# A change to a kernel

A Trainium2 kernel in Tile. Each change is traced through the code before it is run; then its result is given, and at the end why.

## The inputs

From the reference program:

~~~python
D_MODEL = 2048
BATCH = 1
SEQ = 256
DEPTH = 1
MLA_HEADS = 8
MLA_Q_RANK = 512
MLA_KV_RANK = 512
MLA_NOPE = 128
MLA_ROPE = 64
MLA_V = 128
ROPE_THETA = 10000.0
FOX_HEADS = 8
FOX_HEAD_DIM = 128
MIX_WIDTH = MLA_HEADS * MLA_V + FOX_HEADS * FOX_HEAD_DIM
Q_BLOCK = 128
OFF_CQ = 0
OFF_CKV = OFF_CQ + MLA_Q_RANK
OFF_KR = OFF_CKV + MLA_KV_RANK
OFF_FQ = OFF_KR + MLA_ROPE
OFF_FK = OFF_FQ + FOX_HEADS * FOX_HEAD_DIM
OFF_FV = OFF_FK + FOX_HEADS * FOX_HEAD_DIM
OFF_FF = OFF_FV + FOX_HEADS * FOX_HEAD_DIM
IN_WIDTH = OFF_FF + FOX_HEADS
PEER_HEADS = 8
PEER_NKEYS = 128
PEER_EXPERTS = PEER_NKEYS * PEER_NKEYS
PEER_KEY_DIM = 128
PEER_TOPK = 16
PEER_TOKEN_BLOCK = 128
PLE_DIM = 256
ALPHA = (2 * DEPTH) ** 0.25
BETA = (8 * DEPTH) ** -0.25
NORM_EPS = 1e-6
NEG_INF = -1e30
kernel_name = "hybrid_mla_fox_peer_deepnorm"
_drawn_inputs = setup_inputs
def setup_inputs(seed: int = 0) -> dict:
    key = jax.random.key(seed)
    ks = jax.random.split(key, 24)
    f32 = jnp.float32
    def nrm(k, shape, scale):
        return jax.random.normal(k, shape, f32) * scale
    L = DEPTH
    return {
        "x": nrm(ks[0], (BATCH, SEQ, D_MODEL), 1.0),
        "p": nrm(ks[1], (DEPTH, BATCH, SEQ, PLE_DIM), 1.0),
        "positions": jnp.broadcast_to(jnp.arange(SEQ, dtype=jnp.int32)[None, :], (BATCH, SEQ)),
        "w_in": nrm(ks[2], (L, D_MODEL, IN_WIDTH), D_MODEL ** -0.5),
        "b_forget": 1.0 + nrm(ks[3], (L, FOX_HEADS), 0.5),
        "g_q_norm": 1.0 + nrm(ks[4], (L, MLA_Q_RANK), 0.02),
        "w_uq": nrm(ks[5], (L, MLA_Q_RANK, MLA_HEADS * (MLA_NOPE + MLA_ROPE)), MLA_Q_RANK ** -0.5),
        "g_kv_norm": 1.0 + nrm(ks[6], (L, MLA_KV_RANK), 0.02),
        "w_ukv": nrm(ks[7], (L, MLA_KV_RANK, MLA_HEADS * (MLA_NOPE + MLA_V)), MLA_KV_RANK ** -0.5),
        "w_out": nrm(ks[8], (L, MIX_WIDTH, D_MODEL), BETA * MIX_WIDTH ** -0.5),
        "ln1_g": 1.0 + nrm(ks[9], (L, D_MODEL), 0.02),
        "ln1_b": nrm(ks[10], (L, D_MODEL), 0.02),
        "peer_wq": nrm(ks[11], (L, D_MODEL, PEER_HEADS * PEER_KEY_DIM), D_MODEL ** -0.5),
        "peer_keys1": nrm(ks[12], (L, PEER_HEADS, PEER_NKEYS, PEER_KEY_DIM // 2), (PEER_KEY_DIM // 2) ** -0.5),
        "peer_keys2": nrm(ks[13], (L, PEER_HEADS, PEER_NKEYS, PEER_KEY_DIM // 2), (PEER_KEY_DIM // 2) ** -0.5),
        "peer_u": nrm(ks[14], (L, PEER_EXPERTS, D_MODEL), D_MODEL ** -0.5),
        "peer_v": nrm(ks[15], (L, PEER_EXPERTS, D_MODEL), BETA * PEER_HEADS ** -0.5),
        "ple_wgate": nrm(ks[16], (L, D_MODEL, D_MODEL), D_MODEL ** -0.5),
        "ple_wproj": nrm(ks[17], (L, PLE_DIM, D_MODEL), BETA * PLE_DIM ** -0.5),
        "ln2_g": 1.0 + nrm(ks[18], (L, D_MODEL), 0.02),
        "ln2_b": nrm(ks[19], (L, D_MODEL), 0.02),
    }
def setup_inputs(seed=0):
    import zlib
    import numpy as np
    out = dict(_drawn_inputs(seed))
    spreads = {}
    factors = {'g_q_norm': 8.0, 'g_kv_norm': 8.0, 'ln2_g': 2.848, 'ln2_b': 2.912}
    for name, (base, spread) in spreads.items():
        noise = np.random.default_rng([zlib.crc32(name.encode()), seed]).standard_normal(out[name].shape)
        drawn = base * np.exp(spread * noise) if base else spread * noise
        out[name] = __import__('jax').numpy.asarray(drawn.astype(out[name].dtype))
    for name, factor in factors.items():
        out[name] = (out[name] * factor).astype(out[name].dtype)
    return out
~~~

## The kernel

This version passes the check below. Parts that the changes do not touch are left out, as marked.

~~~python
from contextlib import ExitStack
import numpy as np
import concourse.bass as bass
import concourse.tile as tile
from concourse import mybir
from concourse._compat import with_exitstack
F32 = mybir.dt.float32
F32R = mybir.dt.float32r
BF16 = mybir.dt.bfloat16
I32 = mybir.dt.int32
U32 = mybir.dt.uint32
AF = mybir.ActivationFunctionType
OP = mybir.AluOpType
AX = mybir.AxisListType
P = 128
T = 256
D = 2048
KT = D // P
NH = 8
NK = 128
TOPK = 16
ALPHA = 2.0 ** 0.25
EPS = 1e-6
NEG = -1e30
C = 4
NCH = NK // C
# ... lines 27 to 36 left out
def block_kernel(ctx: ExitStack, tc: tile.TileContext, xT, xn, cst, pos, wz, wkf, wfv, wuq, wuk, wuv, wo, wq, wg, wp,
                 pT, keysT, lnrows, ut, vt, out):
    nc = tc.nc
    V, S, G, PE = nc.vector, nc.scalar, nc.gpsimd, nc.tensor
    keep = ctx.enter_context(tc.tile_pool(name="keep", bufs=1))
    stream = ctx.enter_context(tc.tile_pool(name="stream", bufs=1))
    psum = ctx.enter_context(tc.tile_pool(name="psum", bufs=1, space=bass.MemoryType.PSUM))
    dram = ctx.enter_context(tc.tile_pool(name="dram", bufs=1, space=bass.MemoryType.DRAM))
    def bank(tag, name):
        return psum.tile([P, 512], F32, name=name, tag=tag, bufs={"A": 4, "B": 2, "C": 2}[tag])
    def load(src, w=2048):
        r = stream.tile([P, w], F32, name="raw", tag="raw", bufs=3)
        nc.sync.dma_start(r, src)
        return r
    def split(src, lo_eng=None, w=1024):
        hi = stream.tile([P, w], F32R, name="hi", tag="hi", bufs=5)
        lo = stream.tile([P, w], F32R, name="lo", tag="lo", bufs=5)
        S.copy(hi, src)
        (lo_eng or V).tensor_tensor(lo, src, hi.bitcast(F32), op=OP.subtract)
        return hi, lo
    def pieces(src, lo_eng=None):
        r = load(src)
        for i in range(2):
            yield split(r[:, i * 1024:(i + 1) * 1024], lo_eng[i] if isinstance(lo_eng, tuple) else lo_eng)
    def b8(name, shape, dt=F32):
        return keep.tile(shape, dt, name=name, tag="b8", bufs=4)
# ... lines 63 to 70 left out
    acc = keep.tile([P, 2, D], F32, name="acc")
    NHL = [keep.tile([P, KT, 2, T], F32R, name="hl", tag="hl")]
    ph1 = ctx.enter_context(ExitStack())
    p1 = ph1.enter_context(tc.tile_pool(name="p1", bufs=1))
    xhl = NHL[0]
    kfr = stream.tile([P, KT * 72], F32, name="kfr", tag="raw", bufs=3)
    kfw = []
    for g in range(2):
        r = stream.tile([P, 2048], F32, name="raw", tag="raw", bufs=3)
        for q in range(2):
            c = slice((2 * g + q) * 288, (2 * g + q + 1) * 288)
            nc.sync.dma_start(kfr[:, c], wkf[:, c])
            nc.sync.dma_start(r[:, q * 1024:(q + 1) * 1024], xT[g][:, q * 1024:(q + 1) * 1024])
            kfw.append(split(kfr[:, c], w=288))
            rv = r[:, q * 1024:(q + 1) * 1024].rearrange("p (k t) -> p k t", t=T)
            ks = slice(g * 8 + q * 4, g * 8 + q * 4 + 4)
            S.copy(xhl[:, ks, 0], rv)
            V.tensor_tensor(xhl[:, ks, 1], rv, xhl[:, ks, 0].bitcast(F32), op=OP.subtract)
    nc.scalar.dma_start(cs, cst)
    def mm3(ps, whi, wlo, mov, first, last):
        PE.matmul(ps, whi, mov, start=first, stop=False)
        PE.matmul(ps[:, :T], wlo, mov[:, 0], start=False, stop=last)
    def fold(dst, ps, m=P, name="fold"):
        t = stream.tile([P, T], F32, name=name, tag="fold", bufs=4)
        S.copy(t[:m], ps[:m, T:])
        V.tensor_tensor(dst, ps[:m, :T], t[:m], op=OP.add)
    def zblock(src, dst, mov, lo_eng=None):
        ps = bank("A", "zps")
        k = 0
        for hi, lo in pieces(src, lo_eng):
            for j in range(8):
                c = slice(j * P, (j + 1) * P)
                mm3(ps, hi[:, c], lo[:, c], mov[:, k], k == 0, k == KT - 1)
                k += 1
        fold(dst, ps)
    def natural(psl, sts, hi, lo, first, last, n=512):
        nk = len(sts)
        for t in range(2):
            ts = slice(t * P, (t + 1) * P)
            for j in range(nk):
                c = slice(j * n, (j + 1) * n)
                st = sts[j]
                PE.matmul(psl[t], st[:, 0, ts], hi[:, c], start=first and j == 0, stop=False)
                PE.matmul(psl[t], st[:, 0, ts], lo[:, c], start=False, stop=False)
                PE.matmul(psl[t], st[:, 1, ts], hi[:, c], start=False, stop=last and j == nk - 1)
    def head_tile(name):
        return p1.tile([P, T], F32, name=name, tag="heads", bufs=17)
    kf = p1.tile([P, T], F32, name="kf")
    kps = bank("A", "zps")
    for g in range(4):
        hi, lo = kfw[g]
        for j in range(4):
            c = slice(j * 72, (j + 1) * 72)
            k = g * 4 + j
            PE.matmul(kps[:72], hi[:, c], xhl[:, k], start=k == 0, stop=False)
            PE.matmul(kps[:72, :T], lo[:, c], xhl[:, k, 0], start=False, stop=k == KT - 1)
    V.tensor_copy(identb, ident)
    V.tensor_copy(maskb, cc("mask"))
    fold(kf[:72], kps, 72)
    posi = p1.tile([P, T], I32, name="posi", tag="heads", bufs=17)
    nc.scalar.dma_start(posi, bass.AP(tensor=pos.tensor, offset=pos.offset, ap=[[0, P], [1, T]]))
# ... lines 132 to 136 left out
    V.tensor_scalar(ang, ang, cc("freq"), None, op0=OP.mult)
    MAGIC = 12582912.0
    V.tensor_scalar(rt[0], ang, float(1.0 / (2 * np.pi)), MAGIC, op0=OP.mult, op1=OP.add)
    V.tensor_scalar(rt[0], rt[0], MAGIC, None, op0=OP.subtract)
    c1 = 6.28125
    c2 = float(np.float32(np.round((2 * np.pi - c1) * 2 ** 20) / 2 ** 20))
    c3 = float(np.float32(2 * np.pi - c1 - c2))
    for c_ in (c1, c2, c3):
        V.scalar_tensor_tensor(ang, rt[0], -c_, ang, op0=OP.mult, op1=OP.add)
    PI = 3.1415925
    V.tensor_scalar(ang, ang, PI, -PI, op0=OP.min, op1=OP.max)
    S.activation(sinT, ang, AF.Sin)
    S.activation(rt[1], ang, AF.Sin, scale=0.5)
    V.tensor_tensor(rt[1], rt[1], rt[1], op=OP.mult)
    V.tensor_scalar(cosT, rt[1], -2.0, 1.0, op0=OP.mult, op1=OP.add)
    V.tensor_scalar(sinT, sinT, cc("sign"), None, op0=OP.mult)
    def rope(dst, lhs_plain, lhs_swap, src):
        a = bank("C", "rp")
        if lhs_plain is not None:
            PE.matmul(a[:, :T], lhs_plain, src, start=True, stop=True)
        PE.matmul(a[:, T:], lhs_swap, src, start=True, stop=True)
        t = head_tile("rtmp")
        V.tensor_tensor(t, a[:, T:], sinT, op=OP.mult)
        V.tensor_tensor(dst, src if lhs_plain is None else a[:, :T], cosT, op=OP.mult)
        V.tensor_tensor(dst, dst, t, op=OP.add)
# ... lines 162 to 166 left out
    V.tensor_scalar(f[0], kf[F0:F1], cc("bf", F0, F1), None, op0=OP.add)
    V.tensor_scalar(f[1], f[0], -1.0, None, op0=OP.mult)
    V.tensor_tensor(f[1], f[0], f[1], op=OP.min)
    S.activation(f[2], f[1], AF.Exp)
    V.tensor_scalar(f[1], f[2], 1.0, None, op0=OP.add)
    S.activation(f[2], f[1], AF.Ln)
    V.scalar_tensor_tensor(f[1], f[0], 0.0, f[2], op0=OP.min, op1=OP.subtract)
    V.tensor_tensor_scan(f[3], f[1], f[1], 0.0, op0=OP.add, op1=OP.bypass)
    fscale = P ** -0.5
    V.tensor_scalar(f[2], f[3], -1.0 / fscale, None, op0=OP.mult)
    negF = f[2]
    Fq = p1.tile([P, 2, NH], F32, name="Fq")
    fps = bank("C", "fps")
    for t in range(2):
        PE.transpose(fps[:, t * NH:(t + 1) * NH], f[3][:, t * P:(t + 1) * P], ident[F0:F1, F0:F1])
    V.tensor_copy(Fq, fps[:, :2 * NH].rearrange("p (t h) -> p t h", t=2))
    def values(srcs, sts_of):
        v = b8("vals", [P, 2, NH * P])
        for c, plist in enumerate(srcs):
            psl = [bank("A", "nat") for _ in range(2)]
            n = 2 * len(plist)
            i = 0
            for src in plist:
                for hi, lo in pieces(src):
                    natural(psl, sts_of(i), hi, lo, i == 0, i == n - 1)
                    i += 1
            for t in range(2):
                S.copy(v[:, t, c * 512:(c + 1) * 512], psl[t])
# ... lines 195 to 197 left out
    def compressed(blk0, gname):
        hl = b8("chl_" + gname, [P, 4, 2, T], F32R)
        z = [head_tile("cz") for _ in range(4)]
        ms = bank("C", "ms")
        for i in range(4):
            zblock(wz[blk0 + i], z[i], xhl)
            sq = head_tile("sq")
            S.activation(sq, z[i], AF.Square)
            PE.matmul(ms[:, :T], cc("mean"), sq, start=i == 0, stop=i == 3)
        rs = head_tile("rs")
        V.tensor_scalar(rs, ms[:, :T], EPS, None, op0=OP.add)
        S.activation(rs, rs, AF.Sqrt)
        V.reciprocal(rs, rs)
        for i in range(4):
            V.scalar_tensor_tensor(z[i], z[i], cc(gname)[:, i:i + 1], rs, op0=OP.mult, op1=OP.mult)
            S.copy(hl[:, i, 0], z[i])
            V.tensor_tensor(hl[:, i, 1], z[i], hl[:, i, 0].bitcast(F32), op=OP.subtract)
# ... lines 215 to 217 left out
    def attend(h, qT, kT, extra, scale, fcol, v):
        sps = bank("B", "sps")
        pr = p1.tile([P, 384], F32, name="pr", bufs=2)
        st = p1.tile([P, 2, 4], F32, name="st", bufs=2)
        for qb, (c0, n) in enumerate(((0, 128), (128, 256))):
            o = sps[:, c0:c0 + n]
            PE.matmul(o, qT[:, qb * P:(qb + 1) * P], kT[:, :n], start=True, stop=False)
            l, r = extra(qb, n)
            PE.matmul(o, l, r, start=False, stop=False)
            PE.matmul(sps[:, c0 + n - P:c0 + n], identb, maskb, start=False, stop=True)
            m, b, sm = (st[:, qb, i:i + 1] for i in range(3))
            V.reduce_max(m, o, axis=AX.X)
            if fcol is None:
                V.tensor_scalar(b, m, -scale, None, op0=OP.mult)
            else:
                fq_ = fcol[:, qb, h:h + 1]
                V.scalar_tensor_tensor(m, m, scale, fq_, op0=OP.mult, op1=OP.add)
                V.tensor_tensor(b, fq_, m, op=OP.subtract)
            S.activation(pr[:, c0:c0 + n], o, AF.Exp, bias=b, scale=scale, accum_out=sm)
            V.reciprocal(sm, sm)
            V.tensor_scalar(pr[:, c0:c0 + n], pr[:, c0:c0 + n], sm, None, op0=OP.mult)
        tps = bank("C", "tps")
        for i in range(3):
            PE.transpose(tps[:, i * P:(i + 1) * P], pr[:, i * P:(i + 1) * P], ident)
        pt = p1.tile([P, 384], F32, name="pt", bufs=2)
        S.copy(pt, tps[:, :384])
        po = bank("C", "po")
        PE.matmul(po[:, :T], v[:, 0, h * P:(h + 1) * P], pt[:, 0:256], start=True, stop=False)
        PE.matmul(po[:, P:T], v[:, 1, h * P:(h + 1) * P], pt[:, 256:384], start=False, stop=True)
        o = p1.tile([P, 2, T], F32R, name="oT", bufs=12)
        S.copy(o[:, 0], po[:, :T])
        V.tensor_tensor(o[:, 1], po[:, :T], o[:, 0].bitcast(F32), op=OP.subtract)
        return o
    o_fox = []
    for h in range(NH):
        q_, k_ = head_tile("fq"), head_tile("fk")
        zblock(wz[8 + 2 * h], q_, xhl)
        zblock(wz[9 + 2 * h], k_, xhl)
        o_fox.append(attend(
            h, q_, k_, lambda qb, n, h=h: (ident[F0:F1, F0 + h:F0 + h + 1].to_broadcast([8, P]), negF[:, :n]),
            fscale, Fq, fv))
    for t in range(2):
        nc.sync.dma_start(acc[:, t], xn[:, t])
    def up_blocks(srcs, mov, dsts):
        i = 0
        for src in srcs:
            for hi, lo in pieces(src):
                for b in range(2):
                    ps = bank("A", "zps")
                    for k in range(4):
                        c = slice((b * 4 + k) * P, (b * 4 + k + 1) * P)
                        mm3(ps, hi[:, c], lo[:, c], mov[:, k], k == 0, k == 3)
                    fold(dsts[i], ps)
                    i += 1
    qr_raw = [head_tile("qr") for _ in range(4)]
    up_blocks([wuq[2]], cq, qr_raw)
    qr = []
    for i in range(4):
        d_ = head_tile("qrr")
        rope(d_, None, cc("swap"), qr_raw[i])
        qr.append(d_)
    vm = values([[wuv[c]] for c in range(2)], lambda i: [ckv[:, 2 * i + j] for j in range(2)])
    mscale = 192.0 ** -0.5
    def wout_part(c, ktg0, heads, first):
        psl = [bank("A", "nat") for _ in range(2)]
        i = 0
        for g in range(2):
            for hi, lo in pieces(wo[c * 4 + ktg0 + g]):
                natural(psl, [heads[2 * i + j] for j in range(2)], hi, lo, i == 0, i == 3)
                i += 1
        for t in range(2):
            a = acc[:, t, c * 512:(c + 1) * 512]
            if first:
                V.scalar_tensor_tensor(a, a, ALPHA, psl[t], op0=OP.mult, op1=OP.add)
            else:
                V.tensor_tensor(a, a, psl[t], op=OP.add)
    o_mla = []
    for hg in range(2):
        qn = [head_tile("qn") for _ in range(4)]
        kn = [head_tile("kn") for _ in range(4)]
        up_blocks([wuq[hg]], cq, qn)
        up_blocks([wuk[hg]], ckv, kn)
        for j in range(4):
            h = hg * 4 + j
            r0 = 64 * (h % 2)
            o_mla.append(attend(
                h, qn[j], kn[j],
                lambda qb, n, h=h, r0=r0: (qr[h // 2][r0:r0 + 64, qb * P:(qb + 1) * P], kr[r0:r0 + 64, :n]),
                mscale, None, vm))
        for c in (2 * hg, 2 * hg + 1):
            wout_part(c, 2, o_fox, True)
    st1 = keep.tile([P, 2, 4, 6], F32, name="st1")
    for c in range(4):
# ... lines 311 to 330 stand in the diff
        return p2.tile(shape, dt, name=name, tag="tk", bufs=4)
    def c2(name, shape, dt=F32):
        return p2.tile(shape, dt, name=name, tag="c2", bufs=8)
    def c4(name, shape, dt=F32):
        return p2.tile(shape, dt, name=name, tag="c4", bufs=2)
    def ln_stats(stt, t, name):
        mv = keep.tile([P, 2], F32, name=name + "mv", bufs=2)
        V.bn_aggr(mv, stt[:, t])
        V.tensor_scalar(mv[:, 1:2], mv[:, 1:2], EPS, None, op0=OP.add)
# ... lines 340 to 352 stand in the diff
        ht = stream.tile([P, T], F32, name="ht", tag="fold", bufs=4)
# ... lines 354 to 380 stand in the diff
        V.match_replace(tmp, vals[:, 0:8], src, -3e38)
        V.max(vals[:, 8:16], tmp)
        V.max_index(idx[:, 8:16], vals[:, 8:16], tmp)
    tops = []
    for t in range(2):
        tv = p2.tile([P, 2, 3 * P], F32, name="tv", tag="tv", bufs=2)
        tops.append((tv[:, 0, :2 * P].rearrange("p (h i k) -> p h i k", h=NH, i=2),
                     tv[:, 1, :2 * P].bitcast(U32).rearrange("p (h i k) -> p h i k", h=NH, i=2),
                     tv[:, 0, 2 * P:].rearrange("p (h k) -> p h k", h=NH),
                     tv[:, 1, 2 * P:].bitcast(U32).rearrange("p (h k) -> p h k", h=NH)))
    def topk(t, h):
        hv, hi_, cv, ci = tops[t]
        tmp, cand = tk("ttmp", [P, 2 * P]), tk("cand", [P, 256])
        for i in range(2):
            top16(hv[:, h, i], hi_[:, h, i], sc[t][:, h, i * P:(i + 1) * P], tmp[:, i * P:(i + 1) * P])
        V.tensor_tensor(cand.rearrange("p (a b) -> p a b", a=TOPK),
# ... lines 397 to 459 stand in the diff
        cf = tk("cf", [P, 2, NH, TOPK])
        V.tensor_copy(hf, hi_)
# ... lines 462 to 536 stand in the diff
                                        ap=[[NK * TG, P], [P * NK * TG, T // TG], [1, C * TG]]))
        return gb
    def gated(c, j, gb):
        ga = gel.pop(c * C + j)
        gv = ga.rearrange("p (g t) -> p g t", t=TG)
        V.tensor_tensor(gv, gv, gb[:, :, j], op=OP.mult)
        at = c2("act", [P, 2, T], F32R)
        S.copy(at[:, 0], ga)
        V.tensor_tensor(at[:, 1], ga, at[:, 0].bitcast(F32), op=OP.subtract)
        acts[c, j] = at
    st2 = keep.tile([P, 2, 4, 6], F32, name="st2")
# ... lines 548 to 554 stand in the diff
        for t in range(2):
            ts = slice(t * P, (t + 1) * P)
            for q in range(2):
                cs_ = slice(q * 512, (q + 1) * 512)
                PE.matmul(ps[t][q], at[:, 0, ts], hi[:, cs_], start=j == 0, stop=False)
                PE.matmul(ps[t][q], at[:, 0, ts], lo[:, cs_], start=False, stop=False)
            for q in range(2):
                cs_ = slice(q * 512, (q + 1) * 512)
                PE.matmul(ps[t][q], at[:, 1, ts], hi[:, cs_], start=False, stop=j == C - 1)
        if j == C - 1:
            for t in range(2):
                for q in range(2):
                    a = acc[:, t, half * 1024 + q * 512:half * 1024 + (q + 1) * 512]
                    V.tensor_tensor(a, a, ps[t][q], op=OP.add)
    def vlast(half):
        c = NCH - 1
        vs = []
        for pr in range(2):
            vs += list(pieces(vt[c * 2 + half][:, pr * 2048:(pr + 1) * 2048]))
        for t in range(2):
            ts = slice(t * P, (t + 1) * P)
            ps = [bank("AABB"[2 * half + t], "vps") for q in range(2)]
            for j in range(C):
                hi, lo = vs[j]
                at = acts[c, j]
                for w, m, q in ((0, hi, 0), (0, hi, 1), (0, lo, 0), (0, lo, 1), (1, hi, 0), (1, hi, 1)):
                    PE.matmul(ps[q], at[:, w, ts], m[:, q * 512:(q + 1) * 512], start=j == 0 and w == 0 and m is hi,
                              stop=j == C - 1 and w == 1)
            for q in range(2):
                a = acc[:, t, half * 1024 + q * 512:half * 1024 + (q + 1) * 512]
                V.tensor_tensor(a, a, ps[q], op=OP.add)
                V.bn_stats(st2[:, t, 2 * half + q], a)
# ... lines 587 to 593 stand in the diff
    for c in range(NCH):
        if c + 1 < NCH:
            gb = gload(c + 1)
        for j in range(C):
            if nu < NK:
                ublock(nu)
                nu += 1
            if c + 1 < NCH:
                gated(c + 1, j, gb)
            if c + 1 < NCH:
                vpair(c, j // 2, j % 2)
    for half in range(2):
        vlast(half)
    r2 = [b8("r2", [P, D]) for _ in range(2)]
    for i in range(2):
        nc.scalar.dma_start(r2[i], bass.AP(tensor=lnrows.tensor, offset=lnrows.offset + (2 + i) * D,
                                           ap=[[0, P], [1, D]]))
    for t in range(2):
        mv = ln_stats(st2, t, "b")
        for c in range(4):
            cs_ = slice(c * 512, (c + 1) * 512)
            a = acc[:, t, cs_]
            V.scalar_tensor_tensor(a, a, mv[:, 0:1], r2[0][:, cs_], op0=OP.subtract, op1=OP.mult)
            V.scalar_tensor_tensor(a, a, mv[:, 1:2], r2[1][:, cs_], op0=OP.mult, op1=OP.add)
            if c % 2:
                cs2 = slice((c - 1) * 512, (c + 1) * 512)
                nc.sync.dma_start(out[t * P:(t + 1) * P, cs2], acc[:, t, cs2])
def _constants():
    c = np.zeros((P, CW), np.float32)
    i = np.arange(P)
    def put(name, a):
        c[:, CC[name][0]:CC[name][1]] = a
    put("ident", np.eye(P))
    sw = (i // 64) * 64 + (i % 64 + 32) % 64
# ... lines 628 to 644 left out
def _layout(x, p, positions, w_in, b_forget, g_q_norm, w_uq, g_kv_norm, w_ukv, w_out, ln1_g, ln1_b, peer_wq,
            peer_keys1, peer_keys2, peer_u, peer_v, ple_wgate, ple_wproj, ln2_g, ln2_b):
    A = np.ascontiguousarray
    def kmajor(w):
        k, n = w.shape
        return A(w.reshape(k // P, P, n).transpose(1, 0, 2)).reshape(P, -1)
    def chunked(w, g):
        k, n = w.shape
        a = w.reshape(k // (P * g), g, P, n // 512, 512).transpose(3, 0, 2, 1, 4)
        return A(a).reshape(-1, P, g * 512)
    x, w_in, w_uq, w_ukv, w_out = x[0], w_in[0], w_uq[0], w_ukv[0], w_out[0]
    d = {}
    xt = kmajor(A(x.T)).reshape(P, 2, 8 * T)
    d["xT"] = A(xt.transpose(1, 0, 2))
    d["xn"] = A(x.reshape(2, P, D).transpose(1, 0, 2))
    cst = _constants()
    def put(name, a):
        cst[:, CC[name][0]:CC[name][1]] = a
    put("gq", g_q_norm[0].reshape(4, P).T)
    put("gkv", g_kv_norm[0].reshape(4, P).T)
    put("l1g", ln1_g[0].reshape(KT, P).T)
    put("l1b", ln1_b[0].reshape(KT, P).T)
    cst[64:72, CC["bf"][0]] = b_forget[0]
    d["cst"] = cst
    d["pos"] = A(positions)
    cols = [OFF_CQ + i * P for i in range(4)] + [OFF_CKV + i * P for i in range(4)]
    for h in range(NH):
        cols += [OFF_FQ + h * P, OFF_FK + h * P]
    d["wz"] = np.stack([kmajor(w_in[:, c:c + P]) for c in cols])
    d["wkf"] = kmajor(np.concatenate([w_in[:, OFF_KR:OFF_FQ], w_in[:, OFF_FF:IN_W]], 1))
    d["wfv"] = chunked(w_in[:, OFF_FV:OFF_FF], 4)
    uq = w_uq.reshape(512, NH, 192)
    nope = [kmajor(uq[:, h, :128]) for h in range(NH)]
    rp = [kmajor(uq[:, 2 * i:2 * i + 2, 128:].reshape(512, 128)) for i in range(4)]
    d["wuq"] = np.stack([np.concatenate(s, 1) for s in (nope[:4], nope[4:], rp)])
    ukv = w_ukv.reshape(512, NH, 256)
    kn = [kmajor(ukv[:, h, :128]) for h in range(NH)]
    d["wuk"] = np.stack([np.concatenate(s, 1) for s in (kn[:4], kn[4:])])
    d["wuv"] = chunked(A(ukv[:, :, 128:]).reshape(512, 1024), 4)
# ... lines 684 to 690 stand in the diff
    d["lnrows"] = np.concatenate([ln1_g[0], ln1_b[0], ln2_g[0], ln2_b[0]])
    u = peer_u[0].reshape(NK, NK, KT, P)
    d["ut"] = A(u.transpose(1, 3, 2, 0)).reshape(NK, P, KT * NK)
    v = peer_v[0].reshape(NK, NCH, C, 2, 1024)
    d["vt"] = A(v.transpose(1, 3, 0, 2, 4)).reshape(NCH * 2, P, C * 1024)
    return d
_ORDER = ["xT", "xn", "cst", "pos", "wz", "wkf", "wfv", "wuq", "wuk", "wuv", "wo", "wq", "wg", "wp", "pT", "keysT",
          "lnrows", "ut", "vt"]
def kernel(**inputs):
    import concourse.bacc as bacc
    from concourse.bass_utils import run_bass_kernel_spmd
    d = _layout(**{k: np.asarray(v) for k, v in inputs.items()})
    nc = bacc.Bacc("TRN2", target_bir_lowering=False, num_devices=1)
    arrays, args = {}, []
    for name in _ORDER:
        a = np.ascontiguousarray(d[name])
        arrays[f"in_{name}"] = a
        args.append(nc.dram_tensor(f"in_{name}", a.shape, mybir.dt.from_np(a.dtype), kind="ExternalInput").ap())
    out = nc.dram_tensor("out_0", (T, D), F32, kind="ExternalOutput").ap()
    with tile.TileContext(nc) as tc:
        block_kernel(tc, *args, out)
    r = run_bass_kernel_spmd(nc, [arrays], core_ids=[0])
    return r.results[0]["out_0"].reshape(1, T, D)
~~~

## The check

Each version is built for the chip and then run in the instruction-level simulator with its race detector on. The run must end, and the outputs must be finite and agree with the reference within bounds. A version can fail by a data race, a semaphore race, a deadlock, NaN or inf, wrong values, a read of memory that it has not written, or a refusal by the build. The simulator fills memory that was never written with NaN and refuses most reads of bytes that still belong to an earlier tile. Tile gives a tile its slot at its first write; tiles of one tag take their slots in the order in which the code first writes them, while other ready work may be reordered; a deadlock over slots is found when the kernel is built.

## Change 1, to the kernel above

~~~diff
--- before.py
+++ after.py
@@ -311,20 +311,37 @@
         wout_part(c, 0, o_mla, False)
         for t in range(2):
             V.bn_stats(st1[:, t, c], acc[:, t, c * 512:(c + 1) * 512])
+    class Queue:
+        AHEAD = 3
+        def __init__(self, items):
+            self.items, self.raws, self.ready = items, [], []
+            self.used = 0
+        def advance(self, halves):
+            halves = min(halves, 2 * len(self.items))
+            while len(self.raws) < min((halves + 1) // 2 + 2, len(self.items)):
+                self.raws.append(load(self.items[len(self.raws)][0]))
+            while len(self.ready) < halves:
+                n = len(self.ready)
+                i = n % 2
+                self.ready.append(split(self.raws[n // 2][:, i * 1024:(i + 1) * 1024], self.items[n // 2][1][i]))
+        def get(self, ahead=AHEAD):
+            self.advance(self.used + 1 + ahead)
+            self.used += 1
+            return self.ready[self.used - 1]
+    TG = 32
+    TB = 8
+    NU = 13
+    queue = Queue([(wp[i], (G, G)) for i in range(2)] + [(wq[h], (V, G)) for h in range(NH)]
+                  + [(wg[i], (G, G)) for i in range(16)] + [(ut[b], (G, G)) for b in range(NU)])
     phl = stream.tile([P, 2, 2, T], F32R, name="phl", tag="hi", bufs=5)
     praw = load(pT, 512).rearrange("p (k t) -> p k t", k=2)
     S.copy(phl[:, :, 0], praw)
     V.tensor_tensor(phl[:, :, 1], praw, phl[:, :, 0].bitcast(F32), op=OP.subtract)
-    pp = [b8("pp", [P, D]) for _ in range(2)]
-    for c in range(4):
-        psl = [bank("A", "nat") for _ in range(2)]
-        r = load(wp[c], 1024)
-        hi, lo = split(r)
-        natural(psl, [phl[:, j] for j in range(2)], hi, lo, True, True)
-        for t in range(2):
-            S.copy(pp[t][:, c * 512:(c + 1) * 512], psl[t])
+    queue.advance(3)
     ph1.close()
     p2 = ctx.enter_context(tc.tile_pool(name="p2", bufs=1))
+    in_order = ctx.enter_context(ExitStack())
+    in_order.enter_context(tc.manual_schedule())
     def c1(name, shape, dt=F32):
         return p2.tile(shape, dt, name=name, tag="c1", bufs=16)
     def tk(name, shape, dt=F32):
@@ -340,13 +357,21 @@
         S.activation(mv[:, 1:2], mv[:, 1:2], AF.Sqrt)
         V.reciprocal(mv[:, 1:2], mv[:, 1:2])
         return mv
-    for t in range(2):
-        mv = ln_stats(st1, t, "a")
-        for c in range(4):
+    pp = [b8("pp", [P, D]) for _ in range(2)]
+    def project(c):
+        psl = [bank("A", "nat") for _ in range(2)]
+        hi, lo = queue.get()
+        natural(psl, [phl[:, j] for j in range(2)], hi, lo, True, True)
+        for t in range(2):
+            S.copy(pp[t][:, c * 512:(c + 1) * 512], psl[t])
+    mvs = [ln_stats(st1, t, "a") for t in range(2)]
+    for c in range(4):
+        project(c)
+        for t in range(2):
             a = acc[:, t, c * 512:(c + 1) * 512]
-            V.tensor_scalar(a, a, mv[:, 0:1], mv[:, 1:2], op0=OP.subtract, op1=OP.mult)
+            V.tensor_scalar(a, a, mvs[t][:, 0:1], mvs[t][:, 1:2], op0=OP.subtract, op1=OP.mult)
     hhl = keep.tile([P, KT, 2, T], F32R, name="hl", tag="hl")
-    for k in range(KT):
+    def transpose_h(k):
         hp = bank("B" if k % 2 else "C", "hp")
         for t in range(2):
             PE.transpose(hp[:, t * P:(t + 1) * P], acc[:, t, k * P:(k + 1) * P], ident)
@@ -354,27 +379,46 @@
         V.tensor_scalar(ht, hp[:, :T], cc("l1g")[:, k:k + 1], cc("l1b")[:, k:k + 1], op0=OP.mult, op1=OP.add)
         S.copy(hhl[:, k, 0], ht)
         V.tensor_tensor(hhl[:, k, 1], ht, hhl[:, k, 0].bitcast(F32), op=OP.subtract)
-    for c in range(D // T):
+    ky = c4("ky", [P, NH, P])
+    nc.sync.dma_start(ky, keysT.rearrange("p (h n) -> p h n", h=NH))
+    sc = [b8("sc", [P, NH, T]) for _ in range(2)]
+    qh = {}
+    def query_steps(heads):
+        ps = [bank("A", "zps") for _ in heads]
+        w = {}
+        for k in range(KT):
+            if k % 8 == 0 and len(heads) == 1:
+                w[0, k // 8] = queue.get()
+            elif k == 0:
+                for i in range(len(heads)):
+                    for g in range(2):
+                        w[i, g] = queue.get(0)
+            elif k == 12:
+                queue.advance(queue.used + 2)
+            c = slice(k % 8 * P, (k % 8 + 1) * P)
+            for i in range(len(heads)):
+                hi, lo = w[i, k // 8]
+                mm3(ps[i], hi[:, c], lo[:, c], hhl[:, k], k == 0, k == KT - 1)
+            yield
+        for i, h in enumerate(heads):
+            qh[h] = stream.tile([P, T], F32, name="pq", tag="fold", bufs=4)
+            fold(qh[h], ps[i])
+    def scores(h):
+        for i in range(2):
+            sp = bank("BC"[i], "rsps")
+            for t in range(2):
+                PE.matmul(sp[:, t * P:(t + 1) * P], qh[h][i * 64:(i + 1) * 64, t * P:(t + 1) * P],
+                          ky[i * 64:(i + 1) * 64, h], start=True, stop=True)
+            for t in range(2):
+                S.copy(sc[t][:, h, i * P:(i + 1) * P], sp[:, t * P:(t + 1) * P])
+    def norm_rows(c):
         cs_ = slice(c * T, (c + 1) * T)
         for i, op in enumerate((OP.mult, OP.add)):
             row = c1("row", [P, T])
-            nc.scalar.dma_start(row, bass.AP(tensor=lnrows.tensor, offset=lnrows.offset + i * D + c * T,
-                                             ap=[[0, P], [1, T]]))
+            nc.sync.dma_start(row, bass.AP(tensor=lnrows.tensor, offset=lnrows.offset + i * D + c * T,
+                                           ap=[[0, P], [1, T]]))
             for t in range(2):
                 G.tensor_tensor(acc[:, t, cs_], acc[:, t, cs_], row, op=op)
-    ky = c4("ky", [P, NH, P])
-    nc.scalar.dma_start(ky, keysT.rearrange("p (h n) -> p h n", h=NH))
-    sc = [b8("sc", [P, NH, T]) for _ in range(2)]
-    def scores(h):
-        q_ = stream.tile([P, T], F32, name="pq", tag="fold", bufs=4)
-        zblock(wq[h], q_, hhl, (V, G))
-        for i in range(2):
-            sp = bank("BC"[i], "rsps")
-            for t in range(2):
-                PE.matmul(sp[:, t * P:(t + 1) * P], q_[i * 64:(i + 1) * 64, t * P:(t + 1) * P],
-                          ky[i * 64:(i + 1) * 64, h], start=True, stop=True)
-            for t in range(2):
-                S.copy(sc[t][:, h, i * P:(i + 1) * P], sp[:, t * P:(t + 1) * P])
     def top16(vals, idx, src, tmp):
         V.max(vals[:, 0:8], src)
         V.max_index(idx[:, 0:8], vals[:, 0:8], src)
@@ -397,63 +441,9 @@
                         hv[:, h, 0][:, :, None].to_broadcast([P, TOPK, TOPK]),
                         hv[:, h, 1][:, None, :].to_broadcast([P, TOPK, TOPK]), op=OP.add)
         top16(cv[:, h], ci[:, h], cand, tmp)
-    dve_order = tc.manual_schedule(engines={mybir.EngineType.DVE})
-    dve_order.__enter__()
-    for h in range(NH):
-        scores(h)
-        if h:
-            topk(0, h - 1)
-    topk(0, NH - 1)
-    for h in range(NH):
-        topk(1, h)
-    sgs = {}
-    for c in range(4):
-        psl = [bank("A", "nat") for _ in range(2)]
-        i = 0
-        for g in range(4):
-            for hi, lo in pieces(wg[c * 4 + g], G):
-                natural(psl, [hhl[:, 2 * i + j] for j in range(2)], hi, lo, i == 0, i == 7)
-                i += 1
-        for t in range(2):
-            sgs[c, t] = c2("sg", [P, 512])
-            S.activation(sgs[c, t], psl[t], AF.Sigmoid)
-    def embed(c):
-        for t in range(2):
-            cs_ = slice(c * 512, (c + 1) * 512)
-            sg = sgs[c, t]
-            V.tensor_tensor(pp[t][:, cs_], pp[t][:, cs_], sg, op=OP.mult)
-            V.scalar_tensor_tensor(acc[:, t, cs_], acc[:, t, cs_], ALPHA, pp[t][:, cs_], op0=OP.mult, op1=OP.add)
-    gel, acts = {}, {}
-    def ublock(b, ahead=False):
-        ups = bank("B", "ups")
-        k = 0
-        for hi, lo in pieces(ut[b], G if ahead else None):
-            for jj in range(8):
-                s_ = slice(jj * P, (jj + 1) * P)
-                if ahead:
-                    PE.matmul(ups[:, :T], hi[:, s_], hhl[:, k, 0], start=k == 0, stop=False)
-                    PE.matmul(ups[:, :T], hi[:, s_], hhl[:, k, 1], start=False, stop=False)
-                    PE.matmul(ups[:, :T], lo[:, s_], hhl[:, k, 0], start=False, stop=k == KT - 1)
-                    k += 1
-                    continue
-                mm3(ups, hi[:, s_], lo[:, s_], hhl[:, k], k == 0, k == KT - 1)
-                k += 1
-        ga = c1("uga", [P, T])
-        if ahead:
-            S.activation(ga, ups[:, :T], AF.Gelu)
-        else:
-            fold(ga, ups)
-            S.activation(ga, ga, AF.Gelu)
-        gel[b] = ga
-    nu = 0
-    def uahead(n):
-        nonlocal nu
-        while nu < n:
-            ublock(nu, True)
-            nu += 1
     iota16 = iota[:, :TOPK]
-    sel = []
-    def gates(t):
+    gst, sel = {}, {}
+    def gates_start(t):
         hv, hi_, cv, ci = tops[t]
         hf = tk("hf", [P, NH, 2, TOPK])
         cab = tk("cab", [P, 2, NH, TOPK], U32)
@@ -462,75 +452,185 @@
         V.tensor_scalar(cab[:, 0], ci, 4, None, op0=OP.arith_shift_right)
         V.tensor_scalar(cab[:, 1], ci, 15, None, op0=OP.bitwise_and)
         V.tensor_copy(cf, cab)
-        gi, gg = c1("gi", [P, 2, P]), c1("gg", [P, P])
-        for i in range(2):
-            for hh in range(2):
-                hs = slice(hh * 4, hh * 4 + 4)
-                sh = [P, 4, TOPK, TOPK]
-                oh = c4("oh", sh)
-                V.tensor_tensor(oh, cf[:, i, hs][:, :, :, None].to_broadcast(sh),
-                                iota16[:, None, None, :].to_broadcast(sh), op=OP.is_equal)
-                V.tensor_tensor(oh, oh, hf[:, hs, i][:, :, None, :].to_broadcast(sh), op=OP.mult)
-                V.tensor_reduce(gi[:, i, hh * 64:(hh + 1) * 64].rearrange("p (h k) -> p h k", h=4), oh,
-                                axis=AX.X, op=OP.add)
-        ge = tk("ge", [P, NH, TOPK])
-        gs = tk("gs", [P, NH])
+        ge = c1("ge", [P, NH, TOPK])
         V.tensor_tensor(ge, cv, cv[:, :, 0:1].to_broadcast([P, NH, TOPK]), op=OP.subtract)
-        S.activation(ge, ge, AF.Exp)
+        gst[t] = hf, cf, ge, c1("gi", [P, 2, P]), c1("gg", [P, P])
+    def gates_index(t, i, hh):
+        hf, cf, _, gi, _ = gst[t]
+        hs = slice(hh * 4, hh * 4 + 4)
+        sh = [P, 4, TOPK, TOPK]
+        oh = c4("oh", sh)
+        V.tensor_tensor(oh, cf[:, i, hs][:, :, :, None].to_broadcast(sh),
+                        iota16[:, None, None, :].to_broadcast(sh), op=OP.is_equal)
+        V.tensor_tensor(oh, oh, hf[:, hs, i][:, :, None, :].to_broadcast(sh), op=OP.mult)
+        V.tensor_reduce(gi[:, i, hh * 64:(hh + 1) * 64].rearrange("p (h k) -> p h k", h=4), oh,
+                        axis=AX.X, op=OP.add)
+    def gates_exp(t):
+        S.activation(gst[t][2], gst[t][2], AF.Exp)
+    def gates_norm(t):
+        ge, gg = gst[t][2], gst[t][4]
+        gs = c1("gs", [P, NH])
         V.tensor_reduce(gs, ge, axis=AX.X, op=OP.add)
         V.reciprocal(gs, gs)
         V.tensor_tensor(gg.rearrange("p (h k) -> p h k", h=NH), ge,
                         gs[:, :, None].to_broadcast([P, NH, TOPK]), op=OP.mult)
+    def gates_turn(t):
+        gi, gg = gst[t][3], gst[t][4]
         gp = bank("C", "gp")
         for i in range(3):
             PE.transpose(gp[:, i * P:(i + 1) * P], gi[:, i] if i < 2 else gg, ident)
-        gb = p2.tile([P, 5, P], BF16, name="gt", tag="gt", bufs=2)
+        gt = p2.tile([P, 5, P], BF16, name="gt", tag="gt", bufs=2)
         gr = c1("gr", [P, 2, P])
-        S.copy(gb[:, 0:2], gp[:, :256].rearrange("p (i t) -> p i t", i=2))
+        S.copy(gt[:, 0:2], gp[:, :256].rearrange("p (i t) -> p i t", i=2))
         S.copy(gr[:, 0], gp[:, 256:384])
-        V.tensor_copy(gb[:, 2], gr[:, 0])
-        V.tensor_tensor(gr[:, 1], gr[:, 0], gb[:, 2], op=OP.subtract)
-        V.tensor_copy(gb[:, 3], gr[:, 1])
-        V.tensor_tensor(gb[:, 4], gr[:, 1], gb[:, 3], op=OP.subtract)
-        sel.append(gb)
-    uahead(4)
-    gates(0)
-    gates(1)
-    for c in range(4):
-        embed(c)
-    TG = 32
-    TB = 8
-    AHEAD = 13
+        sel[t] = gt, gr
+    def gates_split(t):
+        gt, gr = sel[t]
+        V.tensor_copy(gt[:, 2], gr[:, 0])
+        V.tensor_tensor(gr[:, 1], gr[:, 0], gt[:, 2], op=OP.subtract)
+        V.tensor_copy(gt[:, 3], gr[:, 1])
+        V.tensor_tensor(gt[:, 4], gr[:, 1], gt[:, 3], op=OP.subtract)
+    sgs = {}
+    def embed(c):
+        for t in range(2):
+            cs_ = slice(c * 512, (c + 1) * 512)
+            V.tensor_tensor(pp[t][:, cs_], pp[t][:, cs_], sgs[c, t], op=OP.mult)
+            V.scalar_tensor_tensor(acc[:, t, cs_], acc[:, t, cs_], ALPHA, pp[t][:, cs_], op0=OP.mult, op1=OP.add)
+    gel, acts = {}, {}
+    def uhalves():
+        for b in range(NU):
+            ups = bank("B", "ups")
+            for g in range(2):
+                hi, lo = queue.get()
+                for j in range(8):
+                    k = g * 8 + j
+                    s_ = slice(j * P, (j + 1) * P)
+                    PE.matmul(ups[:, :T], hi[:, s_], hhl[:, k, 0], start=k == 0, stop=False)
+                    PE.matmul(ups[:, :T], hi[:, s_], hhl[:, k, 1], start=False, stop=False)
+                    PE.matmul(ups[:, :T], lo[:, s_], hhl[:, k, 0], start=False, stop=k == KT - 1)
+                if g:
+                    gel[b] = c1("uga", [P, T])
+                    S.activation(gel[b], ups[:, :T], AF.Gelu)
+                yield
     gd = dram.tile([T // TG, P, NK, TG], F32, name="gd")
     iot = p2.tile([P, P, TB], BF16, name="iot")
+    onehot, gsbs = {}, {}
+    def gate_onehots(b):
+        tok = b * TB
+        (gt, _), tl = sel[tok // P], tok % P
+        def row(i):
+            return gt[:, i, tl:tl + TB][:, None, :].to_broadcast([P, P, TB])
+        o1, o2 = c2("o1", [P, P, TB], BF16), c2("o2", [P, P, TB], BF16)
+        V.tensor_tensor(o1, iot, row(0), op=OP.is_equal)
+        V.tensor_tensor(o2, iot, row(1), op=OP.is_equal)
+        og = [c2("og", [P, P, TB], BF16) for _ in range(2)] + [o2]
+        for i in range(3):
+            V.tensor_tensor(og[i], o2, row(2 + i), op=OP.mult)
+        onehot[b] = o1, og
+    def gate_products(b):
+        o1, og = onehot.pop(b)
+        g, q = divmod(b, TG // TB)
+        if q == 0:
+            gsbs[g] = [b8("gsb", [P, NK // 2, TG]) for _ in range(2)]
+        gsb = gsbs[g]
+        for q4 in range(TB // 4):
+            gps = bank("C", "gps")
+            for j in range(4):
+                for i in range(3):
+                    PE.matmul(gps[:, j * P:(j + 1) * P], o1[:, :, q4 * 4 + j], og[i][:, :, q4 * 4 + j],
+                              start=i == 0, stop=i == 2)
+            gv = gps.rearrange("p (j n) -> p n j", j=4)
+            for i in range(2):
+                t0 = q * TB + q4 * 4
+                S.copy(gsb[i][:, :, t0:t0 + 4], gv[:, i * 64:(i + 1) * 64])
+        if q == TG // TB - 1:
+            for i in range(2):
+                nc.sync.dma_start(gd[g, :, i * 64:(i + 1) * 64], gsb[i])
+    q01 = query_steps((0, 1))
+    for k in range(KT + 2):
+        if k < KT:
+            transpose_h(k)
+        if k >= 2:
+            next(q01)
     V.tensor_copy(iot, iota[:, :, None].to_broadcast([P, P, TB]))
-    for g in range(T // TG):
-        gsb = [b8("gsb", [P, NK // 2, TG]) for _ in range(2)]
-        for q in range(TG // TB):
-            tok = g * TG + q * TB
-            gt, tl = sel[tok // P], tok % P
-            def row(i):
-                return gt[:, i, tl:tl + TB][:, None, :].to_broadcast([P, P, TB])
-            o1, o2 = c2("o1", [P, P, TB], BF16), c2("o2", [P, P, TB], BF16)
-            V.tensor_tensor(o1, iot, row(0), op=OP.is_equal)
-            V.tensor_tensor(o2, iot, row(1), op=OP.is_equal)
-            og = [c2("og", [P, P, TB], BF16) for _ in range(2)] + [o2]
-            for i in range(3):
-                V.tensor_tensor(og[i], o2, row(2 + i), op=OP.mult)
-            for q4 in range(TB // 4):
-                gps = bank("C", "gps")
-                for j in range(4):
-                    for i in range(3):
-                        PE.matmul(gps[:, j * P:(j + 1) * P], o1[:, :, q4 * 4 + j], og[i][:, :, q4 * 4 + j],
-                                  start=i == 0, stop=i == 2)
-                gv = gps.rearrange("p (j n) -> p n j", j=4)
-                for i in range(2):
-                    t0 = q * TB + q4 * 4
-                    S.copy(gsb[i][:, :, t0:t0 + 4], gv[:, i * 64:(i + 1) * 64])
+    for h in range(2, NH):
+        qs = query_steps((h,))
+        for k in range(KT):
+            next(qs)
+            if h == 2 and k == 1:
+                next(q01, None)
+            if k == 8:
+                scores(h - 2)
+                if h == 2:
+                    scores(1)
+        next(qs, None)
+        topk(0, h - 2)
+        norm_rows(h - 2)
+    todo = {}
+    def at(n, f, *a):
+        todo.setdefault(n, []).append((f, a))
+    at(0, scores, NH - 2)
+    at(1, scores, NH - 1)
+    for c in (6, 7):
+        at(c - 6, norm_rows, c)
+    order = [(0, 6), (0, 7)] + [(1, h) for h in range(NH)]
+    for i, (t, h) in enumerate(order):
+        at(2 + int(i * 1.6), topk, t, h)
+    for t in range(2):
+        n = 18 + 6 * t
+        at(n, gates_start, t)
         for i in range(2):
-            nc.scalar.dma_start(gd[g, :, i * 64:(i + 1) * 64], gsb[i])
-        uahead(4 + (g + 1) * (AHEAD - 4) // (T // TG))
-    dve_order.__exit__(None, None, None)
+            for hh in range(2):
+                at(n + 1 + 2 * i + hh, gates_index, t, i, hh)
+        at(n + 2, gates_exp, t)
+        at(n + 5, gates_norm, t)
+        at(n + 7 if t == 0 else n + 8, gates_turn, t)
+        at(n + 8, gates_split, t)
+    for c in range(4):
+        at(8 * c + 11, embed, c)
+    n = 0
+    for c in range(4):
+        psl = [bank("A", "nat") for _ in range(2)]
+        for i in range(8):
+            hi, lo = queue.get()
+            natural(psl, [hhl[:, 2 * i + j] for j in range(2)], hi, lo, i == 0, i == 7)
+            if i == 7:
+                for t in range(2):
+                    sgs[c, t] = c2("sg", [P, 512])
+                    S.activation(sgs[c, t], psl[t], AF.Sigmoid)
+            for f_, a_ in todo.pop(n, []):
+                f_(*a_)
+            n += 1
+    uh = uhalves()
+    next(uh)
+    gate_onehots(0)
+    next(uh)
+    for n in sorted(todo):
+        for f_, a_ in todo[n]:
+            f_(*a_)
+    done = 2
+    for b in range(T // TB):
+        if b + 1 < T // TB:
+            gate_onehots(b + 1)
+        gate_products(b)
+        while done < 2 + (b + 1) * 18 // (T // TB):
+            next(uh)
+            done += 1
+    for _ in uh:
+        pass
+    in_order.close()
+    def ublock(b):
+        ups = bank("B", "ups")
+        k = 0
+        for hi, lo in pieces(ut[b]):
+            for jj in range(8):
+                s_ = slice(jj * P, (jj + 1) * P)
+                mm3(ups, hi[:, s_], lo[:, s_], hhl[:, k], k == 0, k == KT - 1)
+                k += 1
+        ga = c1("uga", [P, T])
+        fold(ga, ups)
+        S.activation(ga, ga, AF.Gelu)
+        gel[b] = ga
     def gload(c):
         gb = c4("gb", [P, T // TG, C, TG])
         nc.scalar.dma_start(gb, bass.AP(tensor=gd.tensor, offset=gd.offset + c * C * TG,
@@ -548,7 +648,7 @@
     vps = {}
     def vstep(c, half, j, hi, lo):
         if j == 0:
-            tags = "BBCC" if c >= NCH - AHEAD // C and half else "AAAA"
+            tags = "BBCC" if c >= NCH - NU // C and half else "AAAA"
             vps[c, half] = [[bank(tags[2 * t + q], "vps") for q in range(2)] for t in range(2)]
         ps = vps[c, half]
         at = acts[c, j]
@@ -587,7 +687,7 @@
     def vpair(c, half, pr):
         for i, (hi, lo) in enumerate(pieces(vt[c * 2 + half][:, pr * 2048:(pr + 1) * 2048])):
             vstep(c, half, pr * 2 + i, hi, lo)
-    uahead(AHEAD + 3)
+    nu = NU
     gb = gload(0)
     for j in range(C):
         gated(0, j, gb)
@@ -684,7 +784,7 @@
     d["wo"] = chunked(w_out, 4)
     d["wq"] = np.stack([kmajor(peer_wq[0][:, h * P:(h + 1) * P]) for h in range(NH)])
     d["wg"] = chunked(ple_wgate[0], 4)
-    d["wp"] = chunked(ple_wproj[0], 2)
+    d["wp"] = A(chunked(ple_wproj[0], 2).reshape(2, 2, P, 1024).transpose(0, 2, 1, 3)).reshape(2, P, 2048)
     d["pT"] = kmajor(A(p[0, 0].T))
     k12 = np.concatenate([peer_keys1[0], peer_keys2[0]], 2)
     d["keysT"] = A(k12.transpose(2, 0, 1)).reshape(P, NH * NK)
~~~

### Trace

1. The hunks in order.
 - 311: adds `Queue` over raw (3), hi and lo (5 each). It sets `TG, TB, NU = 32, 8, 13`, loads `wp` as two [P,2048] items, drops the old `pp` loop, and opens `tc.manual_schedule()` for every engine.
 - 340: moves `pp` (b8) to `project`, and keeps two `mv` tiles.
 - 354: adds `query_steps` (A banks), `scores` (B and C) and `norm_rows` (rows now on `nc.sync`).
 - 397 and 462: split `gates` into parts (tk, c1, c4, gt). Add `uhalves` (B, c1), `gate_onehots` (c2), `gate_products` (C, b8, `gd`) and the `todo` timetable. `ublock` becomes the plain form.
 - 548, 587, 684: `NU // C`, `nu = NU`, and the new `wp` layout.

2. `wp` layout. `chunked(.,2)` gives (4, P, 1024). The reshape to (2,2,P,1024), transpose (0,2,1,3) and reshape to (2,P,2048) put chunk 2n+i in columns i*1024 onward. `split(self.raws[n // 2][:, i * 1024:(i + 1) * 1024], ...)` takes exactly that, so `project(c)` receives chunk c. The product is as before.

3. Counts. Items are 2+8+16+13 = 39, so 78 halves. Gets: 4 in `project`, 4 for heads 0 and 1, 12 for heads 2..7, 32 for `wg`, 26 for `uhalves`. The sum is 78. Calls of `next(uh)`: 2 first, then `done` runs to 2+32*18//32 = 20, then the final loop makes 6 more, 26 in all. The caps by `2 * len(self.items)` stop the look-ahead. Every half goes to its own consumer.

4. Raw slots, bufs 3. Does a load wait for a split that sits behind it? `advance(3)` asks for 4 raws before any split. raw[3] needs raw[0], whose readers are `S.copy` and `G.tensor_tensor`. Those need only raw[0] and free hi/lo slots, not the SP queue, so raw[3]'s DMA waits and then goes. Later, at odd n, raws are (n+1)/2+2 and (n-1)/2 are already fully split: exactly 3 live. At n=5, raw[4] takes raw[1]'s slot, whose halves 2 and 3 were split by n=4. At the jump from 8 to 10, raws go from 6 to 7 and raw[6] takes raw[3]'s slot, already split. No cycle.

5. Hi slots, bufs 5, with `phl` in the same tag. First `project`: `phl` and halves 0..3, five tiles. Last: `advance(7)` leaves `phl`, 3, 4, 5, 6, again five, half 2 having been read by `project(2)`. Would a strict ring give half 4 the slot of `phl`, which is still read? The slots come from a free pool.
 - `query_steps((0, 1))`: `get(0)` brings halves to 8, so 4..7 are live. At k=12, halves 8 and 9 arrive with 4 and 6 finished at k=7: four live.
 - Head 2, k=0: used is 8, `advance(12)`, halves 8..11 live; 5 and 7 ended at step 15, which precedes it. At k=8, half 12 makes at most five.
 - `wg` and `ut` hold u..u+3, with u-1 consumed by earlier PE work. The S stream never waits for a PE instruction written after it.

6. Generator trips. The loop to KT+2 calls `next(q01)` 16 times, steps 0..15. Step k-2 reads `hhl[:, k-2]`, written by `transpose_h(k-2)`. The folds run at `next(q01, None)` when h==2, k==1. A banks are then two for q01 and one for head 2, of four. Each ps has its own bank, so `start=k == 0` of one does not clear another's bits.

7. Scores. h=2, k=8 runs `scores(0)` and `scores(1)`; h=3 runs `scores(1)` again. Is that harmful? It rewrites the same values into `sc[t][:, 1]` from `qh[1]`, before `topk(0, 1)` at the end of h=3. `topk(0, 0)` reads head 0 only. The tag "fold" (4) then holds qh[1], a fold tile and qh[2], three tiles. Heads 2..5 come at h=4..7, and heads 6 and 7 at n=0 and 1. Redundant, but correct.

8. Timetable. `topk(0,6)` and `(0,7)` fall at 2 and 3; `topk(1,7)` at 2+int(14.4) = 16. `gates_start(0)` at 18, index 19..22, exp 20, norm 23, turn 25, split 26. For t=1: start 24, index 25..28, exp 26, norm 29, turn and split 32 in that order. Key 32 and `embed(3)` at 35 exceed the last n=31, so do they run? `for n in sorted(todo)` runs them before the products. tk (4): t=0's hf and cf end at 22, before 24 asks for three; the topk tiles end at 16.

9. Other tags.
 - c4 (2): `ky` ends at n=1, then `oh`.
 - b8 (4): pp and sc fill it, sc ends at 16 and pp at the leftovers, before the first `gsb` write.
 - c2 (8): at `gate_onehots(0)` two sg remain plus four, six. In the loop b and b+1 hold eight; b+2 is written after `gate_products(b)`.
 - c1 (16): at most 13 uga plus short-lived tiles; gi, gg, ge, gs and gr are done after one uga.
 - `gate_onehots(0)` reads `sel[0]`, filled at 25 and 26. b=16 reads `sel[1]`, filled in the leftovers.

10. Accumulator. `norm_rows` for c 0..5 follows all `transpose_h` reads; c=6 and 7 run at n=0 and 1. `embed(0)` at 11 is later, and each `embed(c)` follows its sigmoid at 8c+7. The G operands of `norm_rows` are SBUF only (`acc`, `row`), so the Trainium skill's bar on GpSimd in PSUM is kept there.

11. DRAM `gd`. The store moves to `nc.sync`, the loads stay on `nc.scalar`. The Trainium skill's DMA page says neither queue orders a read after a write; only the completion semaphore does. `gd` is a tile and `gload` uses `gd.tensor`, so the dependence is recorded on that tensor. Each store follows q==3, after all 32 token columns are copied. The SP stream's later raw loads wait for earlier splits and, behind a store, for the copies into `gsb` that the store waits for.

12. Tail. `nu = 13`. `gated(0, j)` pops 0..3. In trip c, `gated(c+1, j)` needs 4c+4+j while 13+4c+j is built. nu reaches 128 at c=28, j=2. `NU // C` = 3, so tags "BBCC" start at c=29, with no `ups` using B then. PSUM slots hold.

13. Space. p2 keeps its tag sizes: ge and gs moved into 1 KiB c1 slots, and no tag grew.

14. Weighing. No fault follows from any step. The riskiest access is the half taken ahead under full in-order issue with `phl` holding a hi slot; `self.advance(self.used + 1 + ahead)` limits it to five live tiles. What remains is the behaviour of all-engine manual scheduling at its boundaries. The forecast is a pass.

Verdict before the run: it passes the check (chance of passing: 86 in 100).

### Result

The version passed the check.

## Why change 1 passed

A near version deadlocked:

~~~text
DeadlockException: Deadlock detected!
Tile hi_3352 (needed by I-3354, InstTensorCopy from kernel.py::54) is waiting for a slot of tag 'hi' (without tag= or offset=, a tile's tag is its name) of pool 'stream' (bufs=5); all of that tag's slots are held by hi_3244, hi_3266, hi_3290, hi_3342, hi_3348.
Tile raw_3356 (needed by I-3357, InstDMACopy from kernel.py::49) is waiting for a slot of tag 'raw' (without tag= or offset=, a tile's tag is its name) of pool 'stream' (bufs=3); all of that tag's slots are held by raw_3242, raw_3288, raw_3346.
If the tiles on a line above must be live at the same time, raise bufs= for their tag or give some of them another tag.
[cut]
~~~

From that version to this one:

~~~diff
--- before.py
+++ after.py
@@ -325,6 +325,6 @@
                 i = n % 2
                 self.ready.append(split(self.raws[n // 2][:, i * 1024:(i + 1) * 1024], self.items[n // 2][1][i]))
-        def get(self):
-            self.advance(self.used + 1 + self.AHEAD)
+        def get(self, ahead=AHEAD):
+            self.advance(self.used + 1 + ahead)
             self.used += 1
             return self.ready[self.used - 1]
@@ -393,5 +393,7 @@
                 for i in range(len(heads)):
                     for g in range(2):
-                        w[i, g] = queue.get()
+                        w[i, g] = queue.get(0)
+            elif k == 12:
+                queue.advance(queue.used + 2)
             c = slice(k % 8 * P, (k % 8 + 1) * P)
             for i in range(len(heads)):
~~~

The place that decides is the start of `query_steps((0, 1))` under all-engine `tc.manual_schedule()`. Both heads take their halves at k=0: 4 and 5 for head 0, 6 and 7 for head 1. `w[i, g] = queue.get(0)` advances only to 8, so halves 4..7 hold four of the five `hi` slots. `elif k == 12:` adds 8 and 9 only after the matmuls of steps 0..7 have finished with 4 and 6.

In the near version every `get()` advanced by 3, so the four calls asked for 8, 9, 10 and 11 ready halves at k=0. By the tile numbers, the five holders `hi_3244` to `hi_3348` are halves 4..8, and `hi_3352` is half 9. Its `S.copy` would have to wait for half 4. Half 4 is read through step 7 with `hhl[:, k]`, and from k=3 on those are written by `S.copy(hhl[:, k, 0], ht)` later in the same fixed order. That closes the cycle.

The second line of the message follows from it: `raw_3242`, `raw_3288` and `raw_3346` are raws 4, 5 and 6. `raw_3356`, raw 7, needs the slot of raw 4, which still awaits the split of its second part, half 9, the very split that is blocked; raws 5 and 6 await the splits of halves 10 to 13. The deciding rule, that a tile waits until a slot of its tag is free, is in the message; the order of the S stream is in the code.

On a chip. No chip run of this version is shown, and a pass in the simulator leaves that open.

The trace in hindsight. The forecast was right. Step 5 decided it: `get(0)` brings 8 halves, so 4..7 are live, and 8 and 9 come at k=12, recounted as four live. Step 14's line `self.advance(self.used + 1 + ahead)` does limit the `phl` case to five live tiles, as step 5 counted. At the start of `query_steps((0, 1))` the limit comes from the argument: with ahead 3 that line would make 11 halves ready, so 4..10, seven tiles, would be wanted, and `get(0)` stops at 8. The `phl` case that step 14 calls riskiest stands in both versions, and the near message stops at a later place. The pass settles the doubt over all-engine manual scheduling and the free-pool reading in step 5. No step rested on left-out lines.

To carry over. When a prefetch queue runs under a fixed order on all engines, count the live tiles of each tag wherever several items are taken at once, and check that no look-ahead split needs a slot whose reader depends on work written later on the split's own engine.
